# A change to a kernel

A Trainium2 kernel in raw Bass for eight cores. Each change is traced through the code before it is run; then its result is given, and at the end why.

## The inputs

From the reference program:

~~~python
D_MODEL = 1024
BATCH = 8
SEQ = 2048
DEPTH = 2
DEC_BATCH = 128
DEC_SEQ = 8
PAST_LEN = 16384
PAGE_SIZE = 128
N_META = 16
D_MIX = D_MODEL
D_LRU = D_MIX // 2
LRU_BLOCKS = 8
LRU_BW = D_LRU // LRU_BLOCKS
CONV_W = 4
LRU_C = 8.0
GLA_HEADS = 4
GLA_DV = (D_MIX - D_LRU) // GLA_HEADS
GLA_DK = GLA_DV // 2
GLA_RANK = 16
GLA_GATE_NORM = 16.0
GLA_CHUNK = 64
D_FF = 128 * ((8 * D_MODEL // 3 + 127) // 128)
EPS = 1e-6
D_IN = 2 * D_LRU + 2 * GLA_HEADS * GLA_DK + 2 * GLA_HEADS * GLA_DV + GLA_RANK
kernel_name = "hymba_rglru_gla_macaron_step"
def setup_inputs(seed: int = 0) -> dict:
    key = jax.random.key(seed)
    ks = jax.random.split(key, 40)
    f32 = jnp.float32
    def nrm(k, shape, scale):
        return jax.random.normal(k, shape, f32) * scale
    a0 = jax.random.uniform(ks[14], (DEPTH, D_LRU), f32, minval=0.9, maxval=0.999)
    return {
        "x_prompt": nrm(ks[0], (BATCH, SEQ, D_MODEL), 1.0),
        "x_sample": nrm(ks[1], (DEC_BATCH, DEC_SEQ, D_MODEL), 1.0),
        "state_lru_h": nrm(ks[2], (DEPTH, DEC_BATCH, D_LRU), 0.5),
        "state_lru_conv": nrm(ks[3], (DEPTH, DEC_BATCH, CONV_W - 1, D_LRU), 1.0),
        "state_gla_S": nrm(ks[4], (DEPTH, DEC_BATCH, GLA_HEADS, GLA_DK, GLA_DV), 0.3),
        "meta": nrm(ks[5], (N_META, D_MODEL), 1.0),
        "norm_ffn1": 1.0 + nrm(ks[6], (DEPTH, D_MODEL), 0.02),
        "w_ffn1_gu": nrm(ks[7], (DEPTH, D_MODEL, 2 * D_FF), D_MODEL ** -0.5),
        "w_ffn1_down": nrm(ks[8], (DEPTH, D_FF, D_MODEL), D_FF ** -0.5),
        "norm_mix": 1.0 + nrm(ks[9], (DEPTH, D_MODEL), 0.02),
        "w_in": nrm(ks[10], (DEPTH, D_MODEL, D_IN), D_MODEL ** -0.5),
        "lru_conv_w": nrm(ks[11], (DEPTH, CONV_W, D_LRU), CONV_W ** -0.5),
        "lru_conv_b": nrm(ks[12], (DEPTH, D_LRU), 0.01),
        "lru_wa": nrm(ks[13], (DEPTH, LRU_BLOCKS, LRU_BW, LRU_BW), LRU_BW ** -0.5),
        "lru_ba": nrm(ks[15], (DEPTH, D_LRU), 0.01),
        "lru_wx": nrm(ks[16], (DEPTH, LRU_BLOCKS, LRU_BW, LRU_BW), LRU_BW ** -0.5),
        "lru_bx": nrm(ks[17], (DEPTH, D_LRU), 0.01),
        "lru_lambda": jnp.log(a0) - jnp.log1p(-a0),
        "gla_w_gate2": nrm(ks[18], (DEPTH, GLA_RANK, GLA_HEADS * GLA_DK), GLA_RANK ** -0.5),
        "gla_b_gate": nrm(ks[19], (DEPTH, GLA_HEADS * GLA_DK), 0.1),
        "gla_norm": 1.0 + nrm(ks[20], (DEPTH, GLA_DV), 0.02),
        "w_out": nrm(ks[21], (DEPTH, D_MIX, D_MODEL), D_MIX ** -0.5),
        "norm_ffn2": 1.0 + nrm(ks[22], (DEPTH, D_MODEL), 0.02),
        "w_ffn2_gu": nrm(ks[23], (DEPTH, D_MODEL, 2 * D_FF), D_MODEL ** -0.5),
        "w_ffn2_down": nrm(ks[24], (DEPTH, D_FF, D_MODEL), D_FF ** -0.5),
        "norm_final": 1.0 + nrm(ks[25], (D_MODEL,), 0.02),
    }
~~~

## The kernel

This version passes the check below. Parts that the changes do not touch are left out, as marked.

~~~python
import contextlib
import numpy as np
import concourse.bass as bass
import concourse.mybir as mybir
from concourse.bass_utils import run_bass_kernel_spmd
F32 = mybir.dt.float32
BF16 = mybir.dt.bfloat16
AF = mybir.ActivationFunctionType
ALU = mybir.AluOpType
NCORES = 8
D = 1024
KC = 8
T = 2192
NS = 128
CUT = [0, 362, 728, 1094, 1460, 1826, 2192]
TILES = [(CUT[i], CUT[i + 1] - CUT[i]) for i in range(6)]
NT = 6
W = 366
HALVES = [(0, 1, 2), (3, 4, 5)]
DFF = 2816
NJ = 22
GROUPS = [[0, 1, 2, 3], [4, 5, 6, 7], [8, 9, 10, 11], [12, 13, 14, 15], [16, 17, 18], [19, 20, 21]]
PAGE = 1024
NF, NL, NG, NR = 12, 2, 6, 2
NPG = NF + NL + NG + NR
NMIX = 30
PER_LAYER = 3 * NJ + NMIX + 3 * NJ
NPAGES = 2 * PER_LAYER
PG_BD, PG_MISC, PG_XL, PG_GLA, PG_WO = 0, 1, 2, 10, 22
EPS = 1e-6
NCOLS = 136
NCST = 400 + 362 + 366
NLRU, NGLB = 1, 1
LEADF, LEADM, PART = 120, 0, 1.0
SPREAD = 0
PASSES = 6
POOLS = ((0, 1, 2, 3, 6, 7), (3, 4, 5), (0, 1, 2, 3, 6, 7))
SET_E, SET_L, SET_S, SET_G = 1, 2, 4, 8
TBL = {"exp": SET_E | SET_L, "ln": SET_L, "tanh": SET_E | SET_S | SET_G, "silu": SET_S, "gelu": SET_G}
TBL_NS = 1283.0
SEM_NS = 70.0
PE_LAT = 180.0
class Eng:
    def __init__(self, name, sem):
        self.name = name
        self.sem = sem
        self.count = 0
        self.seen = {}
class PB:
    def __init__(self, pool):
        self.pool = pool
        self.bank = None
        self.seq = -1
        self.left = 0
        self.done = 0.0
class Op:
    def __init__(self, eng, fns, reads, writes, dma_sem, cost, lat, tbl, nbytes, self_sync):
        self.eng = eng
        self.fns = fns
        self.reads = reads
        self.writes = writes
        self.dma_sem = dma_sem
        self.cost = cost
        self.lat = lat
        self.tbl = tbl
        self.nbytes = nbytes
        self.self_sync = self_sync
        self.pbs = [r for r in dict.fromkeys(list(reads) + list(writes)) if r.__class__ is PB]
class Prog:
    def __init__(self, sems):
        self.sems = list(sems)
        self.engs = {}
        self.last_write = {}
        self.readers = {}
        self.dma_cnt = {}
        self.streams = {}
        self.ops = []
        self.pbs = []
        self.info = {}
        self.phase = ''
        self.lead = 0
    def add_engine(self, name):
        self.engs[name] = Eng(name, self.sems.pop())
        self.streams[name] = []
    def new_sem(self):
        s = self.sems.pop()
        self.dma_cnt[id(s)] = 0
        return s
    def add(self, eng, fns, reads=(), writes=(), dma_sem=None, cost=500.0, lat=0.0, tbl=None, nbytes=0, self_sync=True, port=False):
        if fns.__class__ is not list:
            fns = [fns]
        op = Op(eng, fns, tuple(reads), tuple(writes), dma_sem, cost, lat, tbl, nbytes, self_sync)
        op.phase = self.phase
        op.port = port
        op.lead = self.lead
        for b in op.pbs:
            b.left += 1
        self.ops.append(op)
        return op
    def _deps(self, reads, writes):
        toks = {}
        def put(t):
            k = id(t[0])
            if k not in toks or toks[k][1] < t[1]:
                toks[k] = t
# ... lines 106 to 116 left out
    def place(self, op):
# ... lines 118 to 120 left out
        waits = []
# ... lines 122 to 132 left out
        else:
            e.count += 1
            tok = (e.sem, e.count)
            inc = (e.sem, 1)
        self.streams[op.eng].append((waits, op.fns, inc))
        for r in reads:
            self.readers.setdefault(r, {})[id(tok[0])] = tok
# ... lines 140 to 142 left out
    def record(self, fn):
        keep = self.ops
        self.ops = []
        fn()
        out = self.ops
        self.ops = keep
        return out
    def together(self, a, b, part=1.0):
        tot = [sum(o.cost for o in lst if o.eng == "pe") for lst in (a, b)]
        tot[0] *= part
        pos, acc = [0, 0], [0.0, 0.0]
        lst = (a, b)
        while pos[0] < len(a) or pos[1] < len(b):
            k = 0 if pos[1] >= len(b) or (pos[0] < len(a) and acc[0] * tot[1] <= acc[1] * tot[0]) else 1
            o = lst[k][pos[k]]
            pos[k] += 1
            if o.eng == "pe":
                acc[k] += o.cost
            self.ops.append(o)
    def schedule(self):
        ops = self.ops
        n = len(ops)
        for op in ops:
            for b in op.pbs:
                if b.seq < 0:
                    b.seq = len(self.pbs)
                    self.pbs.append(b)
        preds = [set() for _ in range(n)]
        last_w, rdrs = {}, {}
        for i, op in enumerate(ops):
            for r in op.reads:
                if r in last_w:
                    preds[i].add(last_w[r])
            for w in op.writes:
                if w in last_w:
                    preds[i].add(last_w[w])
                preds[i].update(rdrs.get(w, ()))
            for r in op.reads:
                rdrs.setdefault(r, []).append(i)
            for w in op.writes:
                last_w[w] = i
                rdrs[w] = []
            preds[i].discard(i)
        succs = [[] for _ in range(n)]
        for i in range(n):
            for p in sorted(preds[i]):
                succs[p].append(i)
        prio = [op.lead - i for i, op in enumerate(ops)]
        best = None
        ends = []
        for k in range(PASSES):
            got = self.one_pass(preds, succs, prio)
            ends.append(got["end"])
            if best is None or got["end"] < best["end"]:
                best = got
            prio = self.due_times(got, succs)
        for b in self.pbs:
            b.bank = best["banks"][b.seq]
        for i in best["order"]:
            ops[i].t = best["t"][i]
            self.place(ops[i])
        self.info = {"end": best["end"], "busy": best["busy"], "ends": ends}
    def due_times(self, got, succs):
        ops = self.ops
        n = len(ops)
        goal = {}
        acc = 0.0
        for i in got["order"]:
            if ops[i].eng == "pe":
                goal[i] = acc
                acc += ops[i].cost
        due = [0.0] * n
        for i in reversed(got["order"]):
            op = ops[i]
            d = acc
            for s in succs[i]:
                v = due[s] - (0.0 if ops[s].eng == op.eng and op.dma_sem is None else SEM_NS)
                if v < d:
                    d = v
            for s in got["after"].get(i, ()):
                if due[s] - SEM_NS < d:
                    d = due[s] - SEM_NS
            d -= op.cost + op.lat if op.dma_sem is None else op.nbytes + 3000.0
            if i in goal and goal[i] < d:
                d = goal[i]
            due[i] = d
        return [-d for d in due]
    def one_pass(self, preds, succs, prio):
        ops = self.ops
        n = len(ops)
        indeg = [len(p) for p in preds]
        fin = [0.0] * n
        est = [0.0] * n
        when = [0.0] * n
        order = []
        after = {}
        last_of = {}
        for b in self.pbs:
            b.bank = None
            b.left = 0
            b.done = 0.0
        for op in ops:
            for b in op.pbs:
                b.left += 1
        free = {e: 0.0 for e in self.engs}
        ready = {e: [] for e in self.engs}
        for i in range(n):
            if indeg[i] == 0:
                ready[ops[i].eng].append(i)
        bank_free = {b: 0.0 for b in range(8)}
        port = {"dve": 0.0, "pool": 0.0}
        other = {"dve": "pool", "pool": "dve"}
        dma_free = 0.0
        cur = SET_E | SET_L | SET_S | SET_G
# ... lines 257 to 261 left out
        def oldest(pl):
            k = heads[pl]
            lst = lists[pl]
            while k < len(lst) and lst[k].bank is not None:
                k += 1
            heads[pl] = k
            return lst[k].seq if k < len(lst) else 1 << 60
        def pick_bank(b):
            best = None
            old = {pl: oldest(pl) for pl in pools}
            for k in b.pool:
# ... lines 273 to 276 left out
                for pl in pools:
                    if k in pl and old[pl] < b.seq and sum(1 for q in pl if bank_free[q] is not None) <= 1:
                        ok = False
                        break
# ... lines 281 to 283 left out
        def choose(e):
# ... lines 285 to 287 left out
            for i in ready[e]:
                op = ops[i]
                t = est[i]
                ok = True
                for b in op.pbs:
                    if b.bank is None:
                        got = pick_bank(b)
                        if got is None:
                            ok = False
                            break
                        if got[0] > t:
                            t = got[0]
                if not ok:
                    continue
                if t < free[e]:
                    t = free[e]
                if op.port and t < port[other[e]]:
                    t = port[other[e]]
                if e == "act" and op.tbl is not None and not (cur & op.tbl):
                    t += TBL_NS
                cands.append((t, i))
                if best_t is None or t < best_t:
                    best_t = t
            if best_t is None:
                return None
            bi, bt, bp = None, None, None
            for t, i in cands:
                if t <= best_t + 40.0:
                    if bp is None or prio[i] > bp:
                        bi, bt, bp = i, t, prio[i]
            return bt, bi
        cache = {}
        while left:
            best = None
            for e in self.engs:
                if e not in cache:
                    cache[e] = choose(e)
                c = cache[e]
                if c is not None and (best is None or c[0] < best[0]):
                    best = (c[0], c[1], e)
            if best is None:
                raise RuntimeError("nothing can be placed")
            t, i, e = best
# ... lines 331 to 383 left out
        return {"end": max(fin), "busy": busy, "order": order, "t": when, "after": after,
                "banks": [b.bank for b in self.pbs]}
    def final_wait(self, eng, sems):
        e = self.engs[eng]
        for s in sems:
            val = self.dma_cnt[id(s)]
            if val and e.seen.get(id(s), 0) < val:
                e.seen[id(s)] = val
                self.streams[eng].append(([(s, val)], [], None))
    def emit(self, block_map):
        for name, deco in block_map.items():
            stream = self.streams[name]
            def body(h, stream=stream):
                for waits, fns, inc in stream:
                    for sem, val in waits:
                        h.wait_ge(sem, val)
                    for k, fn in enumerate(fns):
                        r = fn(h)
                        if k == len(fns) - 1:
                            r.then_inc(inc[0], inc[1])
            deco(body)
def build_program(cfg):
    nc = bass.Bass("TRN2", target_bir_lowering=False, dynamic_dma_scratch_size=8192)
    xT_d = nc.dram_tensor("xT", [128, KC * T], F32, kind="ExternalInput").ap()
    w_d = nc.dram_tensor("wpages", [NPAGES, 128, PAGE], F32, kind="ExternalInput").ap()
    cols_d = nc.dram_tensor("cols", [128, NCOLS], F32, kind="ExternalInput").ap()
    st_d = nc.dram_tensor("lst", [2, 128, 256], F32, kind="ExternalInput").ap()
    S0_d = nc.dram_tensor("S0", [2, 2, 2, 128, 1024], F32, kind="ExternalInput").ap()
    cst_d = nc.dram_tensor("consts", [128, NCST], F32, kind="ExternalInput").ap()
    yT_d = nc.dram_tensor("yT", [128, KC * T], F32, kind="ExternalOutput").ap()
    so_d = nc.dram_tensor("lso", [2, 128, 256], F32, kind="ExternalOutput").ap()
    po_d = nc.dram_tensor("lpo", [2, 128, 16], F32, kind="ExternalOutput").ap()
    So_d = nc.dram_tensor("So", [2, 128, 256], F32, kind="ExternalOutput").ap()
    Sos_d = nc.dram_tensor("Sos", [2, 2, 2, 128, 1024], F32, kind="ExternalOutput").ap()
    es = contextlib.ExitStack()
    with es:
        x = es.enter_context(nc.sbuf_tensor("x", [128, KC * T], F32))
        ring = es.enter_context(nc.sbuf_tensor("ring", [128, NPG, PAGE], BF16))
        cols = es.enter_context(nc.sbuf_tensor("cols_sb", [128, NCOLS], F32))
        ones = es.enter_context(nc.sbuf_tensor("ones", [128, 128], BF16))
        cst = es.enter_context(nc.sbuf_tensor("cst", [128, NCST], BF16))
        sm = es.enter_context(nc.sbuf_tensor("sm", [128, 112], F32))
        sm3 = es.enter_context(nc.sbuf_tensor("sm3", [128, 160], F32))
        psum = [es.enter_context(nc.psum_tensor(f"ps{i}", [128, 512], F32)) for i in range(8)]
        psumb = [p[:, :].bitcast(BF16) for p in psum]
        sems = [es.enter_context(nc.semaphore(f"s{i}")) for i in range(80)]
        P = Prog(sems)
# ... lines 431 to 433 left out
        osems = {}
        def osem(name):
            if name not in osems:
                osems[name] = P.new_sem()
            return osems[name]
        block = es.enter_context(nc.Block())
        nbuf = [0]
        class Buf:
            def __init__(self, name, words, parts=1):
                t = es.enter_context(nc.sbuf_tensor(name, [128, words], F32))
                self.f = t[:, :]
                self.b = t[:, :].bitcast(BF16)
                self.k = [("buf", nbuf[0], i) for i in range(parts)]
                nbuf[0] += 1
        XW = KC * W // 2
# ... lines 449 to 453 left out
        XN = [Buf(f"XN{i}", XW + 4, KC) for i in range(3)]
        MIX = [Buf(f"MX{i}", XW, KC) for i in range(3)]
# ... lines 456 to 467 left out
        xps = Buf("xps", 256, 4)
        oss = xps
        S0b, S0f = Buf("S0b", 256), Buf("S0f", 512)
# ... lines 471 to 477 left out
        F_POOL, U_POOL, ANY_POOL = POOLS
        def mm_ns(n, k=1):
            return k * (max(n, 100) / 2.4 + 3.0)
        def pe(fns, reads, writes, cost, **kw):
            return P.add("pe", fns, reads, writes, cost=cost, lat=PE_LAT, self_sync=False, **kw)
        def act(fn, reads, writes, n, psum_src=False, ptrs=0, tbl=None):
            return P.add("act", fn, reads, writes, cost=(85.0 if psum_src else 105.0) + 0.833 * n + 92.0 * ptrs, lat=85.0,
                         tbl=TBL.get(tbl))
        def dve(fn, reads, writes, n, kind="tt"):
            c = {"tt": 95 + 1.042 * n, "ptr": 137 + 1.042 * n, "scan": 130 + 2.1 * n, "one": 95 + 1.042 * n}[kind]
            two = n > 100 and kind != "one" and not any(r.__class__ is PB for r in reads)
            return P.add("dve", fn, reads, writes, cost=c, lat=65.0, port=two)
        def pool(fn, reads, writes, n):
            return P.add("pool", fn, reads, writes, cost=220.0 + 1.02 * n, port=True)
        def pool2(fn, reads, writes, n):
            return P.add("pool", fn, reads, writes, cost=150.0 + 2.05 * n, port=True)
        def sp(fn, reads, writes, sem, nbytes):
            return P.add("sp", fn, reads, writes, dma_sem=sem, cost=80.0, nbytes=nbytes / 250.0)
        def xa(t, kc, a=0, b=None):
            s, n = TILES[t]
            b = n if b is None else b
            return x[:, KC * s + kc * n + a:KC * s + kc * n + b]
        slots = dict(F=list(range(NF)), L=list(range(NF, NF + NL)), G=list(range(NF + NL, NF + NL + NG)),
                     R=list(range(NF + NL + NG, NPG)))
# ... lines 502 to 504 left out
        fresh = set()
        class Page:
            def __init__(self, kind, i):
                lst = slots[kind]
                self.s = lst[used[kind] % len(lst)]
                used[kind] += 1
                self.k = ("pg", self.s)
                s = self.s
                self.a = ring[:, s, :]
                after = start_after.pop(i, ())
                if s in fresh:
                    fresh.discard(s)
                    after = [("x", 4, NT - 1)]
                P.add("pool", lambda h: h.dma_start(out=ring[:, s, :], in_=w_d[i]), after, [self.k],
                      dma_sem=page_sem[s], cost=540.0, nbytes=1400.0)
        sp(lambda h: h.dma_start(out=cols[:], in_=cols_d), (), ["cols"], osem("cols"), 70000)
        P.add("dve", lambda h: h.memset(ones[:], 1.0), (), ["ones"], cost=200.0)
        def load_x(t, after=(), parts=2):
            s, n = TILES[t]
            w = KC // parts
            for i in range(parts):
                a, b = KC * s + i * w * n, KC * s + (i + 1) * w * n
                sp(lambda h, a=a, b=b: h.dma_start(out=x[:, a:b], in_=xT_d[:, a:b]), list(after),
                   [("x", kc, t) for kc in range(i * w, i * w + w)], osem(("x", t, i)), 128 * w * n * 4)
        A, B = HALVES
        def warm(k):
            pe([lambda h: h.matmul(psum[5][:, 0:366], lhsT=ones[:], rhs=XN[0].b[:, 0:366], start=True, stop=True)] * k,
               XN[0].k + ["ones"], [PB((5,))], mm_ns(366, k))
        def norm(ti, gcol, dst, dkey, which, on_pe=False, first=False, on_dve=False):
            s, n = TILES[ti]
            ns = nset[which]
            P.lead = LEADF if which == "f" else LEADM
            ps = PB(F_POOL if which == "f" else U_POOL)
            r = ns["r"][ns["c"][0] % len(ns["r"])]
            ns["c"][0] += 1
            q0, q1 = ns["sq"]
# ... lines 541 to 558 left out
            if not on_pe:
                pe(lambda h: h.matmul(psum[ps.bank][:, :n], lhsT=ones[:], rhs=q0.b[:, :n], start=True, stop=True),
                   q0.k + ["ones"], [ps], mm_ns(n))
            act(lambda h: h.activation(out=r.f[:, :n], in_=psum[ps.bank][:, :n], func=AF.Ln, scale=1.0 / D, bias=EPS),
                [ps], r.k, n, psum_src=True, tbl="ln")
# ... lines 564 to 570 left out
        def ffn(l, f, half, base):
            P.phase = "F%d%d %d" % (l, f, half[0])
            def ffn_norm(t):
                n = TILES[t][1]
                b = xnb[t % 3]
                norm(t, l * 64 + (0 if f == 0 else 16), lambda kc, b=b, n=n: b.b[:, kc * n:(kc + 1) * n],
                     lambda kc, b=b: b.k[kc], "f", on_pe=base == 0 and t == 0, first=base == 0 and t == 0, on_dve=base == 0 and half[0] == 0)
            if not SPREAD & 1:
                for t in half:
                    ffn_norm(t)
            for g, js in enumerate(GROUPS):
                pgs = {}
                for t in half:
                    if g == 0 and SPREAD & 1:
                        ffn_norm(t)
                    unit(js, t, base, pgs, [("from", q) for q in B] if base == 0 and half[0] == 0 and t == 0 and g == 3 else [])
        def unit(js, ti, base, pgs, mark):
            n = TILES[ti][1]
            hs_ = hb[ucount[0] % 2]
            ucount[0] += 1
            xb = xnb[ti % 3]
            for jj, j in enumerate(js):
                bks = []
                for w in range(2):
                    if (j, w) not in pgs:
                        pgs[j, w] = Page("F", base + 3 * j + w)
                    pg = pgs[j, w]
                    bk = PB(F_POOL)
                    bks.append(bk)
                    mms = [(lambda h, kc=kc, pg=pg, bk=bk: h.matmul(
                        psum[bk.bank][:, :n], lhsT=pg.a[:, kc * 128:(kc + 1) * 128], rhs=xb.b[:, kc * n:(kc + 1) * n],
                        start=(kc == 0), stop=(kc == KC - 1))) for kc in range(KC)]
                    if j == 0 and w == 0:
                        for kc in range(KC):
                            pe(mms[kc], [pg.k, xb.k[kc]], [bk], mm_ns(n))
                    else:
                        pe(mms, [pg.k] + xb.k, [bk] + mark, mm_ns(n, KC))
                bG, bU = bks
                sg = sgb[ucount[1] % 2]
                ucount[1] += 1
                act(lambda h, sg=sg, bG=bG: h.activation(out=sg.f[:, :n], in_=psum[bG.bank][:, :n], func=AF.Silu),
                    [bG], sg.k, n, psum_src=True, tbl="silu")
                dve(lambda h, sg=sg, bU=bU, jj=jj: h.tensor_tensor(out=hs_[jj].b[:, :n], in0=psum[bU.bank][:, :n],
                                                                  in1=sg.f[:, :n], op=ALU.mult), [bU] + sg.k, hs_[jj].k, n)
            for j in js:
                if (j, 2) not in pgs:
                    pgs[j, 2] = Page("F", base + 3 * j + 2)
            hr = [k for jj in range(len(js)) for k in hs_[jj].k]
            for mc in range(KC):
                bD = PB(ANY_POOL)
                pe([(lambda h, jj=jj, j=j, mc=mc, bD=bD: h.matmul(
                    psum[bD.bank][:, :n], lhsT=pgs[j, 2].a[:, mc * 128:(mc + 1) * 128], rhs=hs_[jj].b[:, :n],
                    start=(jj == 0), stop=(jj == len(js) - 1))) for jj, j in enumerate(js)],
                   [pgs[j, 2].k for j in js] + hr, [bD], mm_ns(n, len(js)))
                dve(lambda h, mc=mc, bD=bD: h.scalar_tensor_tensor(
                    out=xa(ti, mc), in0=psum[bD.bank][:, :n], scalar=0.5, in1=xa(ti, mc), op0=ALU.mult, op1=ALU.add),
                    [bD, ("x", mc, ti)], [("x", mc, ti)], n)
        def final_tile(ti):
            P.phase = "out %d" % ti
            s, n = TILES[ti]
            norm(ti, 128, lambda kc: xa(ti, kc), lambda kc: ("x", kc, ti), "f", on_pe=ti in B)
            for hf in range(2):
                a, b = KC * s + hf * 4 * n, KC * s + (hf * 4 + 4) * n
                sp(lambda h, a=a, b=b: h.dma_start(out=yT_d[:, a:b], in_=x[:, a:b]),
                   [("x", kc, ti) for kc in range(hf * 4, hf * 4 + 4)], (), osem("yT"), 128 * 4 * n * 4)
        def setup():
            P.add("pool", lambda h: h.dma_start(out=cst[:], in_=cst_d), [("x", 4, 2)], ["cst"],
                  dma_sem=osem("cst"), cost=560.0, nbytes=2600.0)
            e_ = sm[:, SPT:SPT + 8]
            ser = sm[:, SPT + 8:SPT + 16]
            lnv = sm[:, SPT + 16:SPT + 24]
            msk = sm[:, SPT + 24:SPT + 32]
            def d(fn, reads, writes):
                P.add("dve", fn, reads, writes, cost=120.0)
            for l in range(2):
                act(lambda h, l=l: h.activation(out=sm[:, SPT + l * 4:SPT + l * 4 + 4], in_=cols[:, l * 64 + 52:l * 64 + 56],
                                                func=AF.Exp, scale=-1.0), ["cols"], ["spt"], 4, tbl="exp")
            act(lambda h: h.activation(out=lnv, in_=e_, func=AF.Ln, bias=1.0, scale=1.0), ["spt"], ["spt"], 8, tbl="ln")
            d(lambda h: h.tensor_scalar(out=ser, in0=e_, scalar1=-1.0 / 6, scalar2=1.0 / 5, op0=ALU.mult, op1=ALU.add),
              ["spt"], ["spt"])
            for cf in (1.0 / 4, 1.0 / 3, 1.0 / 2, 1.0):
                d(lambda h: h.tensor_tensor(out=ser, in0=ser, in1=e_, op=ALU.mult), ["spt"], ["spt"])
                d(lambda h, cf=cf: h.tensor_scalar(out=ser, in0=ser, scalar1=-1.0, scalar2=cf, op0=ALU.mult, op1=ALU.add),
                  ["spt"], ["spt"])
            d(lambda h: h.tensor_tensor(out=ser, in0=ser, in1=e_, op=ALU.mult), ["spt"], ["spt"])
            d(lambda h: h.tensor_single_scalar(out=msk, in_=e_, scalar=0.25, op=ALU.is_lt), ["spt"], ["spt"])
            d(lambda h: h.tensor_tensor(out=ser, in0=ser, in1=lnv, op=ALU.subtract), ["spt"], ["spt"])
            d(lambda h: h.tensor_tensor(out=ser, in0=ser, in1=msk, op=ALU.mult), ["spt"], ["spt"])
            d(lambda h: h.tensor_tensor(out=ser, in0=ser, in1=lnv, op=ALU.add), ["spt"], ["spt"])
            d(lambda h: h.tensor_scalar(out=sm[:, C1:C1 + 8], in0=ser, scalar1=-8.0, scalar2=None, op0=ALU.mult),
              ["spt"], ["dcol"])
            d(lambda h: h.tensor_scalar(out=sm[:, SC2:SC2 + 8], in0=ser, scalar1=-4.0, scalar2=None, op0=ALU.mult),
              ["spt"], ["dcol"])
            for l in range(2):
                for dst, src, w in ((SBA + l * 4, 44, 4), (SBX + l * 4, 48, 4), (SBG + l * 2, 56, 2)):
                    d(lambda h, l=l, dst=dst, src=src, w=w: h.tensor_scalar(
                        out=sm[:, dst:dst + w], in0=cols[:, l * 64 + src:l * 64 + src + w], scalar1=0.5, scalar2=None,
                        op0=ALU.mult), ["cols"], ["hb"])
        acount = [0, 0, 0]
        res_pg = {}
        def mixer(l, mb, half):
            P.phase = "M%d  %d" % (l, half[0])
            if half[0] == 0:
                P.add("dve", lambda h: h.memset(sm[:, HIST:HIST + 16], 0.0), (),
                      [("hist", c) for c in range(4)] + [("hprev", c) for c in range(4)], cost=120.0)
                P.add("dve", lambda h: h.memset(Sf.f[:, :], 0.0), (), Sf.k, cost=350.0)
                P.add("dve", lambda h: h.memset(Sb.f[:, :], 0.0), (), Sb.k, cost=200.0)
                sp(lambda h: h.dma_start(out=xps.f[:, :], in_=st_d[l]), [("x", 4, NT - 1)], xps.k, osem("xps"), 131072)
                res_pg["bd"] = Page("R", mb + PG_BD)
                res_pg["misc"] = Page("R", mb + PG_MISC)
            cb = l * 64
            def xn(ti, kc, a=0, b=None):
                n = TILES[ti][1]
                b = n if b is None else b
                return XN[ti % 3].b[:, kc * n + a:kc * n + b]
            def proj(ti, pg, after=()):
                n = TILES[ti][1]
                bk = PB(U_POOL)
                pe([(lambda h, kc=kc: h.matmul(psum[bk.bank][:, :n], lhsT=pg.a[:, kc * 128:(kc + 1) * 128], rhs=xn(ti, kc),
                                               start=(kc == 0), stop=(kc == KC - 1))) for kc in range(KC)],
                   [pg.k] + XN[ti % 3].k + list(after), [bk], mm_ns(n, KC))
                return bk
            def lru(ti, c, pgs):
                s, n = TILES[ti]
                first = ti == 0
# ... lines 696 to 700 left out
                am = xc
                bx = proj(ti, pgs[0])
                wcol = lambda k: cols[:, cb + 24 + k * 4 + c:cb + 25 + k * 4 + c]
                bcol = cols[:, cb + 40 + c:cb + 41 + c]
# ... lines 705 to 790 left out
            def gla(ti, p, pgs):
# ... lines 792 to 894 left out
                def attn(cs, cl, mask):
                    ba = PB(U_POOL)
                    ab = attT[acount[0] % 2]
                    acount[0] += 1
                    pe([(lambda h, hd=hd: h.matmul(psum[ba.bank][:, hd * 128:hd * 128 + cl], lhsT=ks.b[:, cs:cs + 128],
                                                   rhs=(qa, qb)[hd].b[:, cs:cs + cl], start=True, stop=True)) for hd in range(2)],
                       ks.k + qa.k + qb.k, [ba], mm_ns(cl, 2))
                    dve(lambda h: h.tensor_tensor(
                        out=ab.b[:cl, :].rearrange("p (a b) -> p a b", a=2)[:, :, :cl],
                        in0=psum[ba.bank][:cl, 0:256].rearrange("p (a b) -> p a b", a=2)[:, :, :cl],
                        in1=mask[:cl, :cl].unsqueeze(1).to_broadcast([cl, 2, cl]), op=ALU.mult), [ba, "cst"], ab.k, 2 * cl)
                    return ab
                if first:
                    ab = attn(0, 128, smask)
                    for hd in range(2):
                        pe(lambda h, hd=hd, ab=ab: h.matmul(
                            psum[bO[hd].bank][:, 0:128], lhsT=vS.b[:, hd * 128:(hd + 1) * 128], rhs=ab.b[:, hd * 128:(hd + 1) * 128],
                            start=True, stop=False, skip_group_check=True), vS.k + ab.k, [bO[hd]], mm_ns(128))
                    for qd in range(4):
                        P.add("pool", lambda h, qd=qd: h.dma_start(
                            out=S0b.b[:, :], in_=S0_d[l, p, qd // 2][:, (qd % 2) * 512:(qd % 2) * 512 + 512]), [("x", 4, NT - 1)], S0b.k,
                            dma_sem=osem("S0b"), cost=540.0, nbytes=900.0)
                        for hd in range(2):
                            q = (qa, qb)[hd]
                            pe([(lambda h, k=k, qd=qd, hd=hd, q=q: h.matmul(
                                psum[bO[hd].bank][:, (qd * 4 + k) * 8:(qd * 4 + k) * 8 + 8], lhsT=S0b.b[:, k * 128:(k + 1) * 128],
                                rhs=q.b[:, (qd * 4 + k) * 8:(qd * 4 + k) * 8 + 8], start=False, stop=(qd == 3 and k == 3),
                                skip_group_check=True)) for k in range(4)], S0b.k + q.k, [bO[hd]], mm_ns(64, 4))
                for k, (cs, cl) in enumerate(chunks):
                    vk = vb.b[:cl, k * 256:(k + 1) * 256]
                    ab = attn(cs, cl, maskT)
                    for hd in range(2):
                        q = (qa, qb)[hd]
                        pe(lambda h, hd=hd, q=q, cs=cs, cl=cl: h.matmul(psum[bO[hd].bank][:, cs:cs + cl], lhsT=Sbp, rhs=q.b[:, cs:cs + cl],
                                                                        start=True, stop=False), [Sbr] + q.k, [bO[hd]], mm_ns(cl))
                        pe(lambda h, hd=hd, ab=ab, vk=vk, cs=cs, cl=cl: h.matmul(
                            psum[bO[hd].bank][:, cs:cs + cl], lhsT=vk[:, hd * 128:(hd + 1) * 128],
                            rhs=ab.b[:cl, hd * 128:hd * 128 + cl], start=False, stop=True), [vb.k[k]] + ab.k, [bO[hd]], mm_ns(cl))
                    bS = PB(U_POOL)
                    pe([(lambda h, hd=hd, k=k, vk=vk, cl=cl, bS=bS: h.matmul(
                        psum[bS.bank][hd * 64:hd * 64 + 64, 0:128], lhsT=kt.b[:cl, k * 128 + hd * 64:k * 128 + hd * 64 + 64],
                        rhs=vk[:, hd * 128:(hd + 1) * 128], start=True, stop=True)) for hd in range(2)],
                       [kt.k[k], vb.k[k]], [bS], mm_ns(128, 2))
                    dve(lambda h, k=k, bS=bS: h.scalar_tensor_tensor(
                        out=Sfp, in0=Sfp, scalar=sm3[:, E0 + k:E0 + k + 1], in1=psum[bS.bank][:, 0:128], op0=ALU.mult, op1=ALU.add),
                        [Sfr, ekey, bS], [Sfr], 128, "ptr")
                    pool(lambda h: h.tensor_copy(out=Sbp, in_=Sfp), [Sfr], [Sbr], 128)
                if last:
                    sp(lambda h: h.dma_start(out=So_d[l, :, p * 128:(p + 1) * 128], in_=Sfp), [Sfr], (), osem("So"), 65536)
                mx = MIX[ti % 3]
                for hd in range(2):
# ... lines 946 to 949 left out
                    bn = PB(U_POOL)
                    pe(lambda h, bn=bn: h.matmul(psum[bn.bank][:, :n], lhsT=ones[:], rhs=osq.b[:, :n], start=True, stop=True),
                       osq.k + ["ones"], [bn], mm_ns(n))
                    act(lambda h, bn=bn: h.activation(out=rst.f[:, :n], in_=psum[bn.bank][:, :n], func=AF.Ln, scale=1.0 / 128, bias=EPS),
                        [bn], rst.k, n, psum_src=True, tbl="ln")
                    act(lambda h: h.activation(out=rst.f[:, :n], in_=rst.f[:, :n], func=AF.Exp, scale=-0.5), rst.k, rst.k, n, tbl="exp")
                    bgo = proj(ti, pgs[4 + hd])
                    act(lambda h, bgo=bgo: h.activation(out=sgo.f[:, :n], in_=psum[bgo.bank][:, :n], func=AF.Silu), [bgo], sgo.k, n,
                        psum_src=True, tbl="silu")
                    dve(lambda h, bo=bo: h.scalar_tensor_tensor(out=rst.f[:, :n], in0=psum[bo.bank][:, :n], scalar=cols[:, cb + 58:cb + 59],
                                                                in1=rst.f[:, :n], op0=ALU.mult, op1=ALU.mult),
                        [bo, "cols"] + rst.k, rst.k, n, "ptr")
                    dve(lambda h, h4=h4: h.tensor_tensor(out=mx.b[:, (4 + h4) * n:(5 + h4) * n], in0=rst.f[:, :n], in1=sgo.f[:, :n],
                                                         op=ALU.mult), rst.k + sgo.k, [mx.k[4 + h4]], n)
                if first:
                    sample_states(p, E0 + nch, ekey)
            def sample_states(p, ec, ekey):
                for qd in range(4):
                    src = S0_d[l, p, qd // 2][:, (qd % 2) * 512:(qd % 2) * 512 + 512]
                    dst = Sos_d[l, p, qd // 2][:, (qd % 2) * 512:(qd % 2) * 512 + 512]
                    sp(lambda h, src=src: h.dma_start(out=S0f.f[:, :], in_=src), [("x", 4, NT - 1)], S0f.k, osem("S0f"), 262144)
                    pool(lambda h, qd=qd: h.tensor_tensor(
                        out=S0b.b[:, :].rearrange("p (s k) -> p s k", s=4), in0=kTs.b[:, :].unsqueeze(1).to_broadcast([128, 4, 128]),
                        in1=blk16[:, qd * 4:qd * 4 + 4].unsqueeze(2).to_broadcast([128, 4, 128]), op=ALU.mult),
                        kTs.k + ["cst"], S0b.k, 512)
                    pool(lambda h, qd=qd: h.tensor_tensor(
                        out=S0f.f[:, :].rearrange("p (s v) -> p s v", s=4), in0=S0f.f[:, :].rearrange("p (s v) -> p s v", s=4),
                        in1=sm3[:, ec + qd * 4:ec + qd * 4 + 4].unsqueeze(2).to_broadcast([128, 4, 128]), op=ALU.mult),
                        S0f.k + [ekey], S0f.k, 512)
                    bu = PB(U_POOL)
                    pe([(lambda h, k=k, hd=hd, bu=bu: h.matmul(
                        psum[bu.bank][hd * 64:hd * 64 + 64, k * 128:(k + 1) * 128],
                        lhsT=S0b.b[:, k * 128 + hd * 64:k * 128 + hd * 64 + 64],
                        rhs=vS.b[:, hd * 128:(hd + 1) * 128], start=True, stop=True)) for k in range(4) for hd in range(2)],
                       S0b.k + vS.k, [bu], mm_ns(128, 8))
                    dve(lambda h, bu=bu: h.tensor_tensor(out=S0f.f[:, :], in0=psum[bu.bank][:, :], in1=S0f.f[:, :], op=ALU.add),
                        [bu] + S0f.k, S0f.k, 512)
                    sp(lambda h, dst=dst: h.dma_start(out=dst, in_=S0f.f[:, :]), S0f.k, (), osem("Sos"), 262144)
            def norm_lr(ti):
                n = TILES[ti][1]
                norm(ti, cb + 8, lambda kc, ti=ti: xn(ti, kc), lambda kc, ti=ti: XN[ti % 3].k[kc], "m")
                bl = PB(U_POOL)
                misc = res_pg["misc"]
                pe([(lambda h, kc=kc, bl=bl, ti=ti, n=n: h.matmul(
                    psum[bl.bank][(kc % 4) * 32:(kc % 4) * 32 + 32, :n], lhsT=misc.a[:, kc * 32:kc * 32 + 32], rhs=xn(ti, kc),
                    start=(kc < 4), stop=(kc >= 4), skip_group_check=True)) for kc in range(KC)],
                   [misc.k] + XN[ti % 3].k, [bl], mm_ns(n, 2))
                act(lambda h, ti=ti, n=n, bl=bl: h.activation(out=lrTb[ti % 3].b[:, :n], in_=psum[bl.bank][:, :n], func=AF.Copy),
                    [bl], lrTb[ti % 3].k, n, psum_src=True)
            lpg = lambda c: [Page("L", mb + PG_XL + 2 * c + i) for i in range(2)]
            gpg = lambda p: [Page("G", mb + PG_GLA + 6 * p + i) for i in range(6)]
            def lru_all(c0):
                for c in range(c0, 4):
                    pgs = lpg(c)
                    for ti in half:
                        lru(ti, c, pgs)
            def gla_all(p0):
                for p in range(p0, 2):
                    pgs = gpg(p)
                    for ti in half:
                        gla(ti, p, pgs)
# ... lines 1011 to 1020 left out
            if half[0] == 0:
                sp(lambda h: h.dma_start(out=so_d[l], in_=oss.f[:, :]), oss.k, (), osem("oss"), 131072)
            else:
                sp(lambda h: h.dma_start(out=po_d[l], in_=sm[:, HIST:HIST + 16]),
                   [("hist", c) for c in range(4)] + [("hprev", c) for c in range(4)], (), osem("po"), 8192)
            wo = [Page("W", mb + PG_WO + mc) for mc in range(KC)]
            for ti in half:
                n = TILES[ti][1]
                mx = MIX[ti % 3]
                for mc in range(KC):
                    bo = PB(ANY_POOL)
                    pe([(lambda h, ic=ic, mc=mc, bo=bo, n=n, mx=mx: h.matmul(
                        psum[bo.bank][:, :n], lhsT=wo[mc].a[:, ic * 128:(ic + 1) * 128], rhs=mx.b[:, ic * n:(ic + 1) * n],
                        start=(ic == 0), stop=(ic == KC - 1))) for ic in range(KC)], [wo[mc].k] + mx.k, [bo], mm_ns(n, KC))
                    dve(lambda h, mc=mc, bo=bo, ti=ti, n=n: h.tensor_tensor(out=xa(ti, mc), in0=psum[bo.bank][:, :n], in1=xa(ti, mc),
                                                                           op=ALU.add), [bo, ("x", mc, ti)], [("x", mc, ti)], n)
        load_x(0, parts=4)
        act(lambda h: h.activation(out=sm[:, SPT:SPT + 4], in_=ones[:, 0:4], func=AF.Ln), ["ones"], ["spt"], 4, tbl="ln")
        for b in XN + [gb["ks"] for gb in gbuf]:
            P.add("dve", lambda h, b=b: h.memset(b.f[:, :], 0.0), (), b.k, cost=1300.0 if b in XN else 250.0)
        for gb in gbuf:
            for nm in ("qa", "qb"):
                P.add("dve", lambda h, gb=gb, nm=nm: h.memset(gb[nm].f[:, :], 0.0), (), gb[nm].k, cost=280.0)
        for i in range(2, 12):
            start_after[i] = [("x", 2, 0)]
        load_x(1, [("x", 6, 0), ("pg", 3)], parts=4)
        load_x(2, [("x", 4, 1), ("pg", 9)])
        for t in B:
            load_x(t, [("x", 4, t - 1)])
        fresh.update(slots["L"] + slots["G"] + slots["R"])
        for l in range(2):
            b1 = l * PER_LAYER
            mb = b1 + 3 * NJ
            b2 = mb + NMIX
            if l == 0:
                ffn(0, 0, A, b1)
                setup()
            P.together(P.record(lambda: ffn(l, 0, B, b1)), P.record(lambda: mixer(l, mb, A)), PART)
            P.together(P.record(lambda: ffn(l, 1, A, b2)), P.record(lambda: mixer(l, mb, B)), PART)
            if l == 0:
                ffn(0, 1, B, b2)
                ffn(1, 0, A, b1 + PER_LAYER)
            else:
                def out_a():
                    for t in A:
                        final_tile(t)
                P.together(P.record(lambda: ffn(l, 1, B, b2)), P.record(out_a))
        for t in B:
            final_tile(t)
        P.schedule()
        if cfg.get("show"):
            print(P.info)
        P.final_wait("sp", list(osems.values()))
        P.final_wait("pool", page_sem)
        P.emit({"pe": block.tensor, "act": block.scalar, "dve": block.vector, "pool": block.gpsimd, "sp": block.sync})
    return nc
def _chunk_cols(w, c0, ncols=128):
    return w[:, c0:c0 + ncols].reshape(KC, 128, ncols).transpose(1, 0, 2).reshape(128, KC * ncols)
def build_pages(inp):
    ws = np.zeros((NPAGES, 128, PAGE), np.float32)
    for l in range(2):
        base = l * PER_LAYER
        mb = base + 3 * NJ
        for b0, wgu, wdn in ((base, inp["w_ffn1_gu"][l], inp["w_ffn1_down"][l]),
# ... lines 1085 to 1110 left out
        for mc in range(8):
# ... lines 1112 to 1115 left out
    def put(col, vec, nch):
        c[:, col:col + nch] = vec.reshape(nch, 128).T
# ... lines 1118 to 1132 left out
def build_consts():
    c = np.zeros((128, NCST), np.float32)
    j = np.arange(128)
    c[:, 0:128] = np.eye(128, dtype=np.float32)
    c[:, 128:256] = (j[:, None] <= j[None, :]).astype(np.float32)
    c[:, 256:384] = ((j[:, None] <= j[None, :]) & (j[:, None] // 8 == j[None, :] // 8)).astype(np.float32)
    c[:, 384:400] = (j[:, None] // 8 == np.arange(16)[None, :]).astype(np.float32)
    m = np.ones(362 + 366, np.float32)
    m[list(range(0, 129, 8)) + [244, 362, 362 + 122, 362 + 244]] = 0.0
    c[:, 400:400 + 728] = m[None, :]
    return c
_CFG = {}
# ... lines 1145 to 1172 left out
    yT = [np.concatenate([o["yT"][:, KC * s:KC * (s + n)].reshape(128, KC, n).transpose(1, 0, 2).reshape(D, n)
                          for s, n in TILES], axis=1) for o in outs]
# ... lines 1175 to 1189 left out
~~~

## The check

Each version is built for the chip and then run in the instruction-level simulator with its race detector on. The run must end, and the outputs must be finite and agree with the reference within bounds. A version can fail by a data race, a semaphore race, a deadlock, NaN or inf, wrong values, a read of memory that it has not written, or a refusal by the build. The simulator fills memory that was never written with NaN and refuses most reads of bytes that still belong to an earlier tile.

## Change 1, to the kernel above

~~~diff
--- before.py
+++ after.py
@@ -34,6 +34,7 @@
 LEADF, LEADM, PART = 120, 0, 1.0
 SPREAD = 0
 PASSES = 6
+HOLD = 22000.0
 POOLS = ((0, 1, 2, 3, 6, 7), (3, 4, 5), (0, 1, 2, 3, 6, 7))
 SET_E, SET_L, SET_S, SET_G = 1, 2, 4, 8
 TBL = {"exp": SET_E | SET_L, "ln": SET_L, "tanh": SET_E | SET_S | SET_G, "silu": SET_S, "gelu": SET_G}
@@ -190,12 +191,18 @@
         prio = [op.lead - i for i, op in enumerate(ops)]
         best = None
         ends = []
+        hold = {}
         for k in range(PASSES):
-            got = self.one_pass(preds, succs, prio)
+            got = self.one_pass(preds, succs, prio, hold)
             ends.append(got["end"])
             if best is None or got["end"] < best["end"]:
                 best = got
             prio = self.due_times(got, succs)
+            for i, op in enumerate(ops):
+                if op.dma_sem is not None and op.eng == "pool":
+                    use = [got["t"][q] for q in succs[i] if ops[q].eng == "pe"]
+                    if use:
+                        hold[i] = min(use) - HOLD
         for b in self.pbs:
             b.bank = best["banks"][b.seq]
         for i in best["order"]:
@@ -227,7 +234,7 @@
                 d = goal[i]
             due[i] = d
         return [-d for d in due]
-    def one_pass(self, preds, succs, prio):
+    def one_pass(self, preds, succs, prio, hold):
         ops = self.ops
         n = len(ops)
         indeg = [len(p) for p in preds]
@@ -299,6 +306,8 @@
                             t = got[0]
                 if not ok:
                     continue
+                if i in hold and t < hold[i]:
+                    t = hold[i]
                 if t < free[e]:
                     t = free[e]
                 if op.port and t < port[other[e]]:
@@ -514,7 +523,7 @@
                 after = start_after.pop(i, ())
                 if s in fresh:
                     fresh.discard(s)
-                    after = [("x", 4, NT - 1)]
+                    after = [("quiet", 0, 0, 4)]
                 P.add("pool", lambda h: h.dma_start(out=ring[:, s, :], in_=w_d[i]), after, [self.k],
                       dma_sem=page_sem[s], cost=540.0, nbytes=1400.0)
         sp(lambda h: h.dma_start(out=cols[:], in_=cols_d), (), ["cols"], osem("cols"), 70000)
@@ -583,8 +592,9 @@
                 for t in half:
                     if g == 0 and SPREAD & 1:
                         ffn_norm(t)
-                    unit(js, t, base, pgs, [("from", q) for q in B] if base == 0 and half[0] == 0 and t == 0 and g == 3 else [])
-        def unit(js, ti, base, pgs, mark):
+                    unit(js, t, base, pgs, [("from", q) for q in B] if base == 0 and half[0] == 0 and t == 0 and g == 3 else [],
+                         [("quiet", base, half[0], g)] if t == half[0] else [])
+        def unit(js, ti, base, pgs, mark, quiet):
             n = TILES[ti][1]
             hs_ = hb[ucount[0] % 2]
             ucount[0] += 1
@@ -621,7 +631,7 @@
                 pe([(lambda h, jj=jj, j=j, mc=mc, bD=bD: h.matmul(
                     psum[bD.bank][:, :n], lhsT=pgs[j, 2].a[:, mc * 128:(mc + 1) * 128], rhs=hs_[jj].b[:, :n],
                     start=(jj == 0), stop=(jj == len(js) - 1))) for jj, j in enumerate(js)],
-                   [pgs[j, 2].k for j in js] + hr, [bD], mm_ns(n, len(js)))
+                   [pgs[j, 2].k for j in js] + hr, [bD] + (quiet if mc == 0 else []), mm_ns(n, len(js)))
                 dve(lambda h, mc=mc, bD=bD: h.scalar_tensor_tensor(
                     out=xa(ti, mc), in0=psum[bD.bank][:, :n], scalar=0.5, in1=xa(ti, mc), op0=ALU.mult, op1=ALU.add),
                     [bD, ("x", mc, ti)], [("x", mc, ti)], n)
@@ -634,7 +644,7 @@
                 sp(lambda h, a=a, b=b: h.dma_start(out=yT_d[:, a:b], in_=x[:, a:b]),
                    [("x", kc, ti) for kc in range(hf * 4, hf * 4 + 4)], (), osem("yT"), 128 * 4 * n * 4)
         def setup():
-            P.add("pool", lambda h: h.dma_start(out=cst[:], in_=cst_d), [("x", 4, 2)], ["cst"],
+            P.add("pool", lambda h: h.dma_start(out=cst[:], in_=cst_d), [("quiet", 0, 0, 0)], ["cst"],
                   dma_sem=osem("cst"), cost=560.0, nbytes=2600.0)
             e_ = sm[:, SPT:SPT + 8]
             ser = sm[:, SPT + 8:SPT + 16]
@@ -675,7 +685,7 @@
                       [("hist", c) for c in range(4)] + [("hprev", c) for c in range(4)], cost=120.0)
                 P.add("dve", lambda h: h.memset(Sf.f[:, :], 0.0), (), Sf.k, cost=350.0)
                 P.add("dve", lambda h: h.memset(Sb.f[:, :], 0.0), (), Sb.k, cost=200.0)
-                sp(lambda h: h.dma_start(out=xps.f[:, :], in_=st_d[l]), [("x", 4, NT - 1)], xps.k, osem("xps"), 131072)
+                sp(lambda h: h.dma_start(out=xps.f[:, :], in_=st_d[l]), [("quiet", 0, 0, 4)], xps.k, osem("xps"), 131072)
                 res_pg["bd"] = Page("R", mb + PG_BD)
                 res_pg["misc"] = Page("R", mb + PG_MISC)
             cb = l * 64
@@ -912,7 +922,7 @@
                             start=True, stop=False, skip_group_check=True), vS.k + ab.k, [bO[hd]], mm_ns(128))
                     for qd in range(4):
                         P.add("pool", lambda h, qd=qd: h.dma_start(
-                            out=S0b.b[:, :], in_=S0_d[l, p, qd // 2][:, (qd % 2) * 512:(qd % 2) * 512 + 512]), [("x", 4, NT - 1)], S0b.k,
+                            out=S0b.b[:, :], in_=S0_d[l, p, qd // 2][:, (qd % 2) * 512:(qd % 2) * 512 + 512]), [("quiet", 0, 0, 4)], S0b.k,
                             dma_sem=osem("S0b"), cost=540.0, nbytes=900.0)
                         for hd in range(2):
                             q = (qa, qb)[hd]
@@ -967,7 +977,7 @@
                 for qd in range(4):
                     src = S0_d[l, p, qd // 2][:, (qd % 2) * 512:(qd % 2) * 512 + 512]
                     dst = Sos_d[l, p, qd // 2][:, (qd % 2) * 512:(qd % 2) * 512 + 512]
-                    sp(lambda h, src=src: h.dma_start(out=S0f.f[:, :], in_=src), [("x", 4, NT - 1)], S0f.k, osem("S0f"), 262144)
+                    sp(lambda h, src=src: h.dma_start(out=S0f.f[:, :], in_=src), [("quiet", 0, 0, 4)], S0f.k, osem("S0f"), 262144)
                     pool(lambda h, qd=qd: h.tensor_tensor(
                         out=S0b.b[:, :].rearrange("p (s k) -> p s k", s=4), in0=kTs.b[:, :].unsqueeze(1).to_broadcast([128, 4, 128]),
                         in1=blk16[:, qd * 4:qd * 4 + 4].unsqueeze(2).to_broadcast([128, 4, 128]), op=ALU.mult),
@@ -1045,8 +1055,6 @@
             start_after[i] = [("x", 2, 0)]
         load_x(1, [("x", 6, 0), ("pg", 3)], parts=4)
         load_x(2, [("x", 4, 1), ("pg", 9)])
-        for t in B:
-            load_x(t, [("x", 4, t - 1)])
         fresh.update(slots["L"] + slots["G"] + slots["R"])
         for l in range(2):
             b1 = l * PER_LAYER
@@ -1054,6 +1062,8 @@
             b2 = mb + NMIX
             if l == 0:
                 ffn(0, 0, A, b1)
+                for t in B:
+                    load_x(t, [("quiet", 0, 0, t - 2)])
                 setup()
             P.together(P.record(lambda: ffn(l, 0, B, b1)), P.record(lambda: mixer(l, mb, A)), PART)
             P.together(P.record(lambda: ffn(l, 1, A, b2)), P.record(lambda: mixer(l, mb, B)), PART)
~~~

### Trace

1. The diff in order.
 - `HOLD = 22000.0`: a scheduler constant.
 - `schedule`: a dict `hold`, passed to `one_pass` and filled after each pass for DMA ops of engine "pool" with PE successors.
 - `one_pass` takes `hold`; `choose` raises a candidate's `t` to `hold[i]`.
 - `Page`: the first use of a fresh L/G/R slot reads `("quiet", 0, 0, 4)` in place of `("x", 4, NT - 1)`.
 - `ffn`/`unit`: new argument `quiet`, a one-key list when `t == half[0]`, else empty.
 - `unit`: the down matmul of `mc == 0` also writes that key.
 - `setup`: the `cst` load reads `("quiet", 0, 0, 0)`.
 - `mixer`: the `xps`, `S0b` and `S0f` loads read `("quiet", 0, 0, 4)`.
 - Top level: the loads of x tiles 3, 4, 5 move behind `ffn(0, 0, A, b1)` and read `("quiet", 0, 0, t - 2)`.
 No tile, shape or semaphore name is added.

2. Does each quiet key have a writer earlier in the op list? `ffn(0, 0, A, b1)` has `b1 = 0`, `half[0] = 0`, and GROUPS has six entries, so t = 0 writes `("quiet",0,0,0)` to `("quiet",0,0,5)`. Tile 3 reads g=1, tile 4 g=2, tile 5 g=3, `cst` g=0, the mixer loads g=4. All those adds come after the `ffn(0, 0, A, b1)` call. A fresh slot belongs to L, G or R, while `unit` asks for `Page("F", ...)` from slots 0 to 11, so no fresh page is created inside that ffn. Closed by `slots = dict(F=list(range(NF)), ...` and the call order at the end of `build_program`.

3. Is a key written twice, giving a stray WAW or WAR? The B half of the same ffn writes `("quiet", 0, 3, g)`; the second ffn has base `b2 = 96`; layer 1 has bases from `PER_LAYER = 162`. Only `t == half[0]` passes the list and only `mc == 0` appends it. One writer per key. The key is a tuple, so `r.__class__ is PB` does not count it as a bank, and `[bD] + (quiet if mc == 0 else [])` joins two lists.

4. Is the moved x load still ahead of every use of its bytes? Tile t occupies columns from `KC * s` with width `KC * n`, so tiles 3 to 5 are disjoint from 0 to 2. `ffn(0, 0, A, b1)` calls `ffn_norm(t)` and `unit` for t in (0,1,2) only, and its printed accesses go through `xa(ti, mc)` with that ti. The first printed use of tiles 3 to 5 is `ffn(l, 0, B, b1)` in `together`, after the loads. Each load writes `("x", kc, t)` for kc 0..3 or 4..7, so `preds[i].add(last_w[r])` orders the residual update, which reads `("x", mc, ti)`. The norm's body is partly left out; its reads of x are not printed.

5. Do the old reads carry an order that something else needed? `("x", 4, NT - 1)` on `xps`, `S0b`, `S0f` and the pages named bytes that these DMAs never touch; each still writes its own key. S0b, middle trip qd=1: the PE matmuls of qd=0 read `S0b.k`, so the qd=1 DMA waits for them through `rdrs`, and they waited for the first DMA. S0f: the `Sos` store reads `S0f.k`, and the next load writes it, so store and load alternate. `xps` for layer 1 writes keys that the `oss` store reads. For `cst`, tile 2 is likewise unrelated.

6. Can a DMA semaphore now be filled by two transfers in flight? The Trainium skill warns that a partial count says nothing about which bytes landed when two DMAs share one semaphore. The x loads of tiles 3 to 5 are no longer chained by `("x", 4, t - 1)`, so they may overlap. Their semaphores are `osem(("x", t, i))`, one per part: six semaphores, each used once and waited at its full count. For a page slot, the next DMA writes `("pg", s)` and waits for the matmuls that read the previous page. `S0b`, `S0f` and `xps` are serial by step 5. `yT` has several transfers, but `final_wait` asks for its total. The number of semaphores taken is unchanged.

7. Does a PE token mean what the waiting DMA needs? The op has a list of matmuls, and `emit` puts `then_inc` on the last one. Quiet guards no bytes; it only delays the load. A firing at completion or earlier would both be harmless to data.

8. Can the new waits form a cycle on the queues? SP now holds loads waiting on PE, and PE waits on SP for x of tiles 0 to 2. Those come from `load_x(0..2)`, which depend on `("x",6,0)`, `("pg",3)`, `("x",4,1)` and `("pg",9)`, none of them quiet. `preds` takes only earlier indices, so the graph is acyclic. `schedule` places ops in `best["order"]`, one global order used for all streams, so a queue entry waits only on tokens placed before it. The head of every queue can be reached in that order.

9. Does `hold` break scheduling? The first pass has it empty. Afterwards `min(use) - 22000.0` may be negative; `t < hold[i]` then changes nothing. A positive hold raises `t` and never removes a candidate, so `best_t is None` gets no new cause by itself. A held pool DMA merely loses to an earlier pool op. `succs[i]` indexes the same ops in all passes, and `got["t"]` is the `when` list. The only printed call of `one_pass` carries the fourth argument, as `unit`'s call carries its sixth.

10. Could another order strand PSUM banks, or open a bank race? The order and the bank choice change together: `b.bank = best["banks"][b.seq]` comes from the same pass as `best["order"]`. The printed part of `pick_bank` refuses the last free bank of a pool to a younger buffer when an older one waits. The rest of `pick_bank`, `place` and `_deps` is left out; the diff does not alter them. A stranding is possible in principle, and no printed line produces it.

11. Operand legality: every instruction is as before, with only dependency lists changed. The moved loads are HBM to SBUF issued from SP; the page loads casting F32 to BF16 stay on the GpSimd queue, as the Trainium skill requires for a cast.

12. Weighing: the riskiest new access is the late load of tiles 3 to 5 against its first use; it is closed by the program order of `load_x(t, [("quiet", 0, 0, t - 2)])` ahead of `together`, with the `("x", kc, t)` keys. The residue is the bank search under a changed order, unlikely to fail. The forecast is a pass.

Verdict before the run: it passes the check (chance of passing: 91 in 100).

### Result

The version passed the check. It also gave the right result on a Trainium2 chip.

## Why change 1 passed

A near version failed with a semaphore race:

~~~text
SemaphoreRace: PE (I-19449) waits for semaphore $127 s27 >= 32, which can be met by SP (I-34875) (incremented it to 16), SP (I-34877) (incremented it to 32) and also by SP (I-34879) (incremented it to 48), SP (I-34881) (incremented it to 64): on hardware the wait may pass after either.
~~~

From that version to this one:

~~~diff
--- before.py
+++ after.py
@@ -643,6 +643,5 @@
                 a, b = KC * s + hf * 4 * n, KC * s + (hf * 4 + 4) * n
                 sp(lambda h, a=a, b=b: h.dma_start(out=yT_d[:, a:b], in_=x[:, a:b]),
-                   [("x", kc, ti) for kc in range(hf * 4, hf * 4 + 4)] + ([("quiet", PER_LAYER + 3 * NJ + NMIX, 3, 3 + ti)] if ti in A else []),
-                   (), osem("yT"), 128 * 4 * n * 4)
+                   [("x", kc, ti) for kc in range(hf * 4, hf * 4 + 4)], (), osem("yT"), 128 * 4 * n * 4)
         def setup():
             P.add("pool", lambda h: h.dma_start(out=cst[:], in_=cst_d), [("quiet", 0, 0, 0)], ["cst"],
~~~

The easiest place to break was the new key: a reader placed before its writer makes the writer wait for the reader. In this version each printed read of a `quiet` key follows `ffn(0, 0, A, b1)`, which writes keys 0 to 5 once, so the PE op never has an earlier reader. `preds[i].update(rdrs.get(w, ()))` is the line that would otherwise reverse the order.

The near version's `yT` stores also read `("quiet", PER_LAYER + 3 * NJ + NMIX, 3, 3 + ti)`. Its writer is the down matmul of the last `ffn(l, 1, B, b2)`, which `together` interleaves with `out_a`. A store listed first makes that matmul wait on `osem("yT")`, which all stores share. The message shows it: PE waits for `s27 >= 32`, and the increments to 16 and 32 can be exchanged with those to 48 and 64. The waiter is likely the group-3 down matmul of tile 3, after both stores of tile 0; the message names no key.

The passing stores read only `x`, which nothing rewrites later, so only `final_wait` at the full total uses that semaphore. The rule comes from the message, and the Trainium skill's DMA page agrees: a partial count on a semaphore shared by transfers in flight, where the uncounted ones are ordered neither after the wait nor after the counted increments, does not show which of them landed.

The trace in hindsight. Steps 2, 3 and 6 decided it: every key is written once, before its readers, and `yT` is waited on only at its total.

Step 8 is false where it says the early loads "depend on `("x",6,0)`, `("pg",3)`, `("x",4,1)` and `("pg",9)`". No `Page` exists when `load_x(1)` and `load_x(2)` are called, so the two `pg` keys have no writer yet; the later page loads into slots 3 and 9 wait for those x loads instead. Its acyclic conclusion stands, since `preds` takes earlier indices only.

Step 10 rested on left-out parts of `pick_bank`, `place` and `_deps`, and step 4 left the norm's reads open. The result settles both doubts for the simulated run, and the right chip result agrees.

To carry over. When a scheduling key is added to an operation list, check that its writer is listed before every reader; otherwise the writer waits on the reader. If that reader is a DMA on a semaphore that later transfers, ordered neither after that wait nor after the increments it counts, also increment, the wait is at a partial count and races.
